# A change to a kernel

A Trainium2 kernel in raw Bass. Each change is traced through the code before it is run; then its result is given, and at the end why.

## The inputs

From the reference program:

~~~python
D_MODEL = 1024
BATCH = 1
SEQ = 1024
DEPTH = 1
DEC_BATCH = 8
DEC_SEQ = 4
PAST_LEN = 256
PAGE_SIZE = 128
N_META = 16
ATT_WIDTH = D_MODEL // 2
POOL_WIDTH = D_MODEL - ATT_WIDTH
N_ATT_HEADS = 4
HEAD_DIM = ATT_WIDTH // N_ATT_HEADS
QK_DIM = HEAD_DIM // 2
ROPE_DIM = QK_DIM // 4
ROPE_THETA = 500000.0
POOL_WINDOWS = (2, 4, 8, 16)
N_POOL_GROUPS = len(POOL_WINDOWS)
POOL_GROUP_DIM = POOL_WIDTH // N_POOL_GROUPS
POOL_STATE = max(POOL_WINDOWS) - 1
IN_WIDTH = 3 * ATT_WIDTH + POOL_WIDTH
N_KEYS = 128
N_EXPERTS = N_KEYS * N_KEYS
PEER_HEADS = 8
PEER_QDIM = 256
PEER_HALF = PEER_QDIM // 2
PEER_TOPK = 16
PEER_BLOCK = 128
Q_BLOCK = 128
EPS = 1e-6
NEG = -1e30
kernel_name = 'hymba_diffattn_pool_peer_step'
_drawn_inputs = setup_inputs
def setup_inputs(seed: int = 0) -> dict:
    key = jax.random.key(seed)
    ks = jax.random.split(key, 26)
    f32 = jnp.float32
    n_pages = PAST_LEN // PAGE_SIZE
    n_pool = (DEC_BATCH * n_pages * 5) // 4
    nrm = lambda k, s, sc: jax.random.normal(k, s, f32) * sc
    gain = lambda k, s: 1.0 + 0.05 * jax.random.normal(k, s, f32)
    perm = jax.random.permutation(ks[5], n_pool)[:DEC_BATCH * n_pages]
    return {
        'x_prompt': nrm(ks[0], (BATCH, SEQ, D_MODEL), 1.0),
        'x_sample': nrm(ks[1], (DEC_BATCH, DEC_SEQ, D_MODEL), 1.0),
        'cache_k': nrm(ks[2], (DEPTH, n_pool, PAGE_SIZE, N_ATT_HEADS, 2 * QK_DIM), 1.0),
        'cache_v': nrm(ks[3], (DEPTH, n_pool, PAGE_SIZE, N_ATT_HEADS, HEAD_DIM), 1.0),
        'state_pool': nrm(ks[4], (DEPTH, DEC_BATCH, POOL_STATE, POOL_WIDTH), 1.0),
        'page_table': perm.reshape(DEC_BATCH, n_pages).astype(jnp.int32),
        'meta_tokens': nrm(ks[6], (N_META, D_MODEL), 1.0),
        'norm1_g': gain(ks[7], (DEPTH, D_MODEL)),
        'w_in': nrm(ks[8], (DEPTH, D_MODEL, IN_WIDTH), D_MODEL ** -0.5),
        'q_norm_g': gain(ks[9], (DEPTH, QK_DIM)),
        'k_norm_g': gain(ks[10], (DEPTH, QK_DIM)),
        'lambda_q1': nrm(ks[11], (DEPTH, QK_DIM), 0.1),
        'lambda_k1': nrm(ks[12], (DEPTH, QK_DIM), 0.1),
        'lambda_q2': nrm(ks[13], (DEPTH, QK_DIM), 0.1),
        'lambda_k2': nrm(ks[14], (DEPTH, QK_DIM), 0.1),
        'subln_g': gain(ks[15], (DEPTH, HEAD_DIM)),
        'w_pool': nrm(ks[16], (DEPTH, N_POOL_GROUPS, POOL_GROUP_DIM, POOL_GROUP_DIM), POOL_GROUP_DIM ** -0.5),
        'b_pool': nrm(ks[17], (DEPTH, N_POOL_GROUPS, POOL_GROUP_DIM), 0.02),
        'pool_scale': gain(ks[18], (DEPTH, POOL_WIDTH)),
        'w_out': nrm(ks[19], (DEPTH, D_MODEL, D_MODEL), D_MODEL ** -0.5),
        'norm2_g': gain(ks[20], (DEPTH, D_MODEL)),
        'w_query': nrm(ks[21], (DEPTH, D_MODEL, PEER_HEADS * PEER_QDIM), D_MODEL ** -0.5),
        'sub_keys': nrm(ks[22], (DEPTH, PEER_HEADS, 2, N_KEYS, PEER_HALF), PEER_HALF ** -0.5),
        'w_u': nrm(ks[23], (DEPTH, N_EXPERTS, D_MODEL), D_MODEL ** -0.5),
        'w_v': nrm(ks[24], (DEPTH, N_EXPERTS, D_MODEL), 0.3),
    }
def setup_inputs(seed=0):
    import zlib
    import numpy as np
    out = dict(_drawn_inputs(seed))
    spreads = {}
    factors = {'b_pool': 3.407}
    for name, (base, spread) in spreads.items():
        noise = np.random.default_rng([zlib.crc32(name.encode()), seed]).standard_normal(out[name].shape)
        drawn = base * np.exp(spread * noise) if base else spread * noise
        out[name] = __import__('jax').numpy.asarray(drawn.astype(out[name].dtype))
    for name, factor in factors.items():
        out[name] = (out[name] * factor).astype(out[name].dtype)
    return out
~~~

## The kernel

This version passes the check below. Parts that the changes do not touch are left out, as marked.

~~~python
import math
from contextlib import ExitStack
import concourse.bass as bass
from concourse import mybir
import numpy as np
F32 = mybir.dt.float32
BF16 = mybir.dt.bfloat16
I32 = mybir.dt.int32
U32 = mybir.dt.uint32
ALU = mybir.AluOpType
ACT = mybir.ActivationFunctionType
AX = mybir.AxisListType
P = 128
D = 1024
DC = D // P
# ... lines 16 to 20 left out
INW = 3 * ATT + 512
META = 16
SEQ = 1024
SEQS = 8
NEW = 4
PAST = 256
# ... lines 27 to 29 left out
LAST = TILES - 1
TAIL = META + SEQ - LAST * P
ROWS8 = TAIL + SEQS * NEW
KEYS = LAST * P
KTW = KEYS + ROWS8
WINDOWS = (2, 4, 8, 16)
STATE = 15
PH = 8
NK = 128
TOPK = 16
GROUPS = 2 * PH
# ... lines 41 to 47 left out
SW = PAST + ROWS8
FOLD = 64
ROWSF = FOLD + ROWS8
TOPU = 10
# ... lines 52 to 56 left out
class Plan:
# ... lines 58 to 61 left out
    sample_out = sample0 + samplew * SEQS // GRP
# ... lines 63 to 65 left out
    x1 = project + 2 * DC
# ... lines 67 to 69 left out
    take = (route + DC, route + 2 * DC, route + 3 * DC, route + 4 * DC)
    top = take[0] + 1
    gate = top + 4 * TOPU
# ... lines 73 to 80 left out
    def __call__(self, sem, more=1):
# ... lines 82 to 84 left out
        for sem, n in self.count.items():
            self.eng.sem_inc(sem, -n)
        self.count = {}
def build(nc, x, xT, g1T, w_in, gqk, cs, mt, mst, state, w_pool, b_poolT, scaleT, wqT, skT, g2T, g2b, lams,
          rows01, w_out, subT, mask, mext, msam, ktc, vc, pages, wuv, iota,
          y_all, k_all, v_all, p_last, state_old):
    with ExitStack() as ctx:
# ... lines 92 to 95 left out
        def sem(name):
            return ctx.enter_context(nc.semaphore(name))
        sam_dram = nc.dram_tensor("sam_dram", [P, ATT], F32).ap()
        qp_dram = nc.dram_tensor("qp_dram", [TILES, P, 1024], F32).ap()
        big1 = sb("big1", 16384)
        big2 = sb("big2", 16384)
        KT = sb("KT", HEADS * KTW)
        V = sb("V", TILES * ATT)
        work = sb("work", 4096)
        h2c = sb("h2c", D)
        g2w = sb("g2w", D)
        maskw = sb("maskw", 512)
        qpw = sb("qpw", 1024)
        slot5 = sb("slot5", 2 * D)
        ext = sb("ext", 2 * ROWS8 + P)
        emask = sb("emask", ROWS8)
        ident = sb("ident", P)
        fold_id = sb("fold_id", ROWS8)
        diag = sb("diag", SLOTS * P)
        idx_n = sb("idx_n", PICKS, I32)
        idx_c = sb("idx_c", PICKS, I32)
        gate_n = sb("gate_n", PICKS)
        gate_c = sb("gate_c", PICKS)
        dots = sb("dots", SLOTS)
        gel = sb("gel", SLOTS)
        amp = sb("amp", SLOTS)
# ... lines 122 to 128 stand in the diff
        att = maskw
        w_route = big2[:, :].rearrange("p (c n) -> p c n", c=DC)
        KT3 = KT[:, :].rearrange("p (h n) -> p h n", h=HEADS)
        V3 = V[:, :].rearrange("p (t n) -> p t n", t=TILES)
        def part(lo, n):
            return big2[:, lo:lo + n]
        hxT = [part(0, 1024), part(1024, 1024)]
        hx = [part(2048, 1024), part(3072, 1024)]
        hqk = [part(4096, 1024), part(5120, 1024)]
        hsq = part(6144, 1024)
        hgqk = part(7168, 1024)
        hp = [part(8192, 512), part(8704, 512)]
        hdT = part(9216, 512)
        hqp = [part(9728, 1024), part(10752, 1024)]
        hmt = [part(11776, 1024), part(12800, 1024)]
        hcs = [part(13824, ROPE), part(13840, ROPE)]
        hwp = part(13856, 512)
        hst = part(14368, 512)
        hmst = part(14880, 512)
        hrope = part(15392, 512)
        hg1 = part(15904, DC)
        e0, e1, aT, x1n = (work[:, a:a + 1024] for a in (0, 1024, 2048, 3072))
        scores = work[:, 0:2048].rearrange("p (g n) -> p g n", g=GROUPS)
        cand = work[:, 0:2048].rearrange("p (h n) -> p h n", h=PH)
        onehot = work[:, 0:2048].rearrange("p (h k j) -> p h k j", h=PH, k=TOPK)
        skT_sb = work[:, 0:2048].rearrange("p (j n) -> p j n", j=GROUPS)
        qT = qpw[:, 0:512].rearrange("p (h n) -> p h n", h=HEADS)
        pyT = qpw[:, 512:1024].rearrange("p (g n) -> p g n", g=HEADS)
        sv = qpw[:, 0:256].rearrange("p (g k) -> p g k", g=GROUPS)
        si = qpw[:, 256:512].bitcast(U32).rearrange("p (g k) -> p g k", g=GROUPS)
        sif = qpw[:, 512:768].rearrange("p (g k) -> p g k", g=GROUPS)
# ... lines 160 to 164 left out
        sam = big1[:, 8192:16384]
# ... lines 166 to 169 left out
        msam_sb = [sam[:, 3008 + SW * g:3008 + SW * (g + 1)] for g in range(SEQS // GRP)]
# ... lines 171 to 189 left out
        Y = pb("Y", 1024)
        S0 = pb("S0", 1024)
        S1 = pb("S1", 1024)
        T = pb("T", 512)
        O = pb("O", 512)
        S = [S0, S1]
        zbank = [Y[:, 0:512], Y[:, 512:1024], S0[:, 0:512], S0[:, 512:1024]]
# ... lines 197 to 200 left out
        pe_own, act_own, dve_own, pool_own = sem("pe_own"), sem("act_own"), sem("dve_own"), sem("pool_own")
        c_w_in = [sem(f"c_w_in{c}") for c in range(DC)]
# ... lines 203 to 205 left out
        c_pe = sem("c_pe")
        c_sp = sem("c_sp")
        ident_pe, ident_act = sem("ident_pe"), sem("ident_act")
        eps_ready = sem("eps_ready")
        p0_ready = sem("p0_ready")
        x_in = [sem("x_in0"), sem("x_in1")]
        xT_in = [sem("xT_in0"), sem("xT_in1")]
        mt_in = [sem("mt_in0"), sem("mt_in1")]
        cs_in = [sem("cs_in0"), sem("cs_in1")]
        in_free = sem("in_free")
        xg_ready = sem("xg_ready")
        z_ready = sem("z_ready")
        z_free = sem("z_free")
        sq_ready = sem("sq_ready")
        r1_ready = sem("r1_ready")
        qk_raw = sem("qk_raw")
        ss16_ready, rs16_ready = sem("ss16_ready"), sem("rs16_ready")
        qk_ready = sem("qk_ready")
        k_store = sem("k_store")
        v_store = sem("v_store")
        qp_store = sem("qp_store")
        stored = sem("stored")
        qk_free = sem("qk_free")
        p_ready = sem("p_ready")
        qTp_ready, qTp_free = sem("qTp_ready"), sem("qTp_free")
# ... lines 231 to 238 stand in the diff
        folded = sem("folded")
        route_w = sem("route_w")
        wo_in, wo_ready = sem("wo_in"), sem("wo_ready")
        lam_ready, lam_done = sem("lam_ready"), sem("lam_done")
        a_over = sem("a_over")
        x1n_free = sem("x1n_free")
        mask_in = sem("mask_in")
        qp_in = sem("qp_in")
        x1_in = sem("x1_in")
        s_free = sem("s_free")
        s_ready = sem("s_ready")
        nm_ready, exp_ready = sem("nm_ready"), sem("exp_ready")
        a_ready, a_used = sem("a_ready"), sem("a_used")
        t_free, t_ready = sem("t_free"), sem("t_ready")
        t_evac = sem("t_evac")
        o_ready, o_free = sem("o_ready"), sem("o_free")
        att_raw = sem("att_raw")
        ss4_ready, rs4_ready = sem("ss4_ready"), sem("rs4_ready")
        att_ready = sem("att_ready")
        proj_ready = sem("proj_ready")
        x1_ready, x1_sq = sem("x1_ready"), sem("x1_sq")
# ... lines 260 to 282 left out
        def tile_rows(t):
            return P if not isinstance(t, int) or t < LAST else ROWS8
        @block.sync
        def _(sp):
            n = Counter(sp)
            def head_load(t, par):
                sp.wait_ge(in_free, n(in_free))
                sp.dma_start(hxT[par], xT[t]).then_inc(xT_in[par], 16)
                sp.dma_start(hx[par], x[t]).then_inc(x_in[par], 16)
                sp.dma_start(hcs[par], cs[t]).then_inc(cs_in[par], 16)
                sp.dma_start(hmt[par], mt[t]).then_inc(mt_in[par], 16)
            def head_store(t, par):
                r = tile_rows(t)
                sp.wait_ge(k_store, n(k_store))
                sp.dma_start(k_all[t][0:r, :], hqk[par][0:r, 512:1024]).then_inc(stored, 16)
                sp.wait_ge(v_store, n(v_store))
                sp.dma_start(v_all[t][0:r, :], V3[0:r, t, :]).then_inc(stored, 16)
                if r < P:
                    sp.dma_start(p_last, hp[par][0:r, :]).then_inc(stored, 16)
                sp.wait_ge(qp_store, n(qp_store, 2))
                sp.dma_start(qp_dram[t], hqp[par]).then_inc(stored, 16)
                sp.wait_ge(stored, n(stored, 64 if r < P else 48))
                sp.sem_inc(qk_free, 1)
# ... lines 306 to 313 stand in the diff
                    sp.dma_start(g2c, g2T).then_inc(c_dve, 16)
                    sp.dma_start(subc, subT).then_inc(c_dve, 16)
                    sp.dma_start(r01, rows01).then_inc(c_dve, 16)
                    sp.dma_start(emask[:, :], mext).then_inc(c_dve, 16)
# ... lines 318 to 328 stand in the diff
            n.settle()
            with sp.Fori(0, LAST // 2) as j:
                head_load(2 * j + 1, 1)
                head_store(2 * j, 0)
# ... lines 333 to 345 stand in the diff
                sp.dma_start(qpw[:, :], qp_dram[t]).then_inc(qp_in, 16)
            def x_load(t):
                sp.wait_ge(x1n_free, n(x1n_free))
                sp.dma_start(x1n, x[t]).then_inc(x1_in, 16)
            def sample_load():
                for g in range(SEQS // GRP):
                    sp.dma_start(msam_sb[g], msam[g]).then_inc(sam_in, 16)
                sp.dma_start(sam_q.rearrange("p h n -> p (h n)"), qp_dram[LAST][:, 0:512]).then_inc(sam_in, 16)
                for i in range(2 * SEQS):
                    g, what, b = i // (2 * GRP), (ktc, vc)[i // GRP % 2], i % GRP
                    sp.wait_ge(kv_free, n(kv_free))
                    for j in range(PAGES):
                        at = (GRP * g + b) * PAGES + j
                        page = sp.value_load(pt[0:1, at:at + 1], min_val=0, max_val=ktc.shape[0] - 1)
                        sp.dma_start(sam_kv[i % 2][:, j * 512:(j + 1) * 512], what[page]).then_inc(kv_in[i % 2], 16)
                sp.wait_ge(sam_store, n(sam_store))
                sp.dma_start(sam_dram, sam_o).then_inc(stored, 16)
                sp.wait_ge(stored, n(stored, 16))
                sp.sem_inc(sam_stored, 1)
            def y_out(t):
                r = tile_rows(t)
                sp.wait_ge(y_store, n(y_store))
                sp.dma_start(y_all[t][0:r, :], (aT if r == P else e0)[0:r, :]).then_inc(stored, 16)
                sp.wait_ge(stored, n(stored, 16))
# ... lines 370 to 375 stand in the diff
            with sp.Fori(0, LAST - 1) as t:
                x_load(t + 1)
                a_load(t + 2)
                y_out(t)
                n.settle()
            x_load(LAST)
            sp.wait_ge(add_free, n(add_free))
            sp.dma_start(add_o, sam_dram).then_inc(add_in, 16)
            y_out(LAST - 1)
            y_out(LAST)
        @block.gpsimd
        def _(pool):
            n = Counter(pool)
            pool.memset(ident[:, :], 0.0).then_inc(pool_own, 1)
            pool.memset(hp[1], 0.0).then_inc(p0_ready, 1)
            pool.wait_ge(pool_own, n(pool_own))
            pool.affine_select(out=ident[:, :], in_=ident[:, :], compare_op=ALU.not_equal, fill=1.0,
                               base=0, pattern=[[-1, P]], channel_multiplier=1).then_inc(pool_own, 1)
            pool.wait_ge(pool_own, n(pool_own))
            pool.memset(fold_id[:, :], 0.0).then_inc(pool_own, 1)
            pool.wait_ge(pool_own, n(pool_own))
# ... lines 397 to 400 left out
            pool.sem_inc(ident_pe, 1)
# ... lines 402 to 404 left out
            def head(par):
                pool.wait_ge(xT_in[par], n(xT_in[par], 16))
                v = hxT[par].rearrange("p (c n) -> p c n", c=DC)
                pool.tensor_tensor(v, v, hg1.unsqueeze(2).to_broadcast([P, DC, P]), ALU.mult).then_inc(pool_own, 1)
# ... lines 409 to 412 left out
                head(1)
                n.settle()
            head(0)
            pool.sem_inc(head_over, 1)
            n.settle()
            def gather(r, steps):
                for k in range(steps):
                    if k == 0:
                        pool.wait_ge(idx_lo, n(idx_lo))
                    if k == PICKS // 2:
                        pool.wait_ge(idx_hi, n(idx_hi))
                    pool.wait_ge(slot_free[SLOT[k]], n(slot_free[SLOT[k]]))
                    pool.indirect_dma_start(ring[SLOT[k]][0:r, :], None, wuv,
                                            bass.IndirectOffsetOnAxis(ap=idx_c[0:r, k:k + 1], axis=0)
                                            ).then_inc(landed[SLOT[k]], 16)
                n.settle()
            with pool.Fori(0, LAST):
                gather(P, PICKS)
            gather(ROWSF, PICKS // 2)
        @block.tensor
        def _(pe):
# ... lines 434 to 448 stand in the diff
                mm.then_inc(qTp_ready, 1)
                pe.wait_ge(kTp_free, n(kTp_free))
                for h in range(HEADS):
                    mm = pe.transpose(kTp[:, h * P:(h + 1) * P], hqk[par][:, 512 + h * P:512 + (h + 1) * P], ident[:, :])
# ... lines 453 to 458 stand in the diff
                    mm = pe.matmul(dTp[:, s], hp[1 - par][:, s], hmt[par][:, 512 + g * P:512 + (g + 1) * P],
                                   start=False, stop=not last)
                    if last:
                        r = SEQS * STATE
                        mm = pe.matmul(dTp[:, s], hst[0:r, s], hmst[0:r, s], start=False, stop=True)
                mm.then_inc(dTp_ready, 1)
                pe.wait_ge(dT_ready, n(dT_ready))
                pe.wait_ge(py_free, n(py_free))
                for g in range(4):
# ... lines 468 to 478 stand in the diff
            with pe.Fori(1, LAST // 2):
                head(0)
# ... lines 481 to 487 stand in the diff
                if j % 4 == 0:
                    pe.wait_ge(wq_in[j // 4], n(wq_in[j // 4], 16))
                pe.wait_ge(fold_free, n(fold_free))
                bank = S[j % 2]
                for c in range(DC):
                    mm = pe.matmul(bank[:, c * P:(c + 1) * P], wqT_sb[:, j, c * P:(c + 1) * P], skT_sb[:, j, :],
# ... lines 494 to 500 stand in the diff
                c, m = divmod(u, 2)
                r = slice(QK * c, QK * c + QK)
                if h == 0 and u == 0:
                    pe.wait_ge(qp_in, n(qp_in, 16))
                if u == 0:
                    pe.wait_ge(s_free, n(s_free))
                mm = pe.matmul(S[c][:, m * 512:(m + 1) * 512], qT[r, h, :], KT3[r, h, m * 512:(m + 1) * 512],
                               start=True, stop=True)
                if m == 1 and not last:
                    mm.then_inc(s_ready, 1)
                if u == 3 and last:
                    pe.wait_ge(t_free, n(t_free))
                    for c in range(2):
                        r = slice(QK * c, QK * c + QK)
                        pe.matmul(T[:, c * ROWS8:(c + 1) * ROWS8], qT[r, h, :], KT3[r, h, KEYS:KTW],
                                  start=True, stop=True).then_inc(pe_own, 1)
                        pe.wait_ge(pe_own, n(pe_own))
                    pe.sem_inc(s_ready, 2)
            def flip(m, last):
                if m == 2:
                    if last:
# ... lines 522 to 527 left out
                for i in range(4):
                    b = 4 * m + i
                    mm = pe.transpose(T[:, i * P:(i + 1) * P], e0[:, b * P:(b + 1) * P], ident[:, :])
                mm.then_inc(t_ready, 1)
            def values(h, u, last):
# ... lines 533 to 537 left out
                for b in (2 * u, 2 * u + 1):
                    mm = pe.matmul(O[:, h * P:(h + 1) * P], aT[:, b * P:(b + 1) * P], V3[:, b, h * P:(h + 1) * P],
                                   start=(b == 0), stop=(b == LAST - 1) and not last, skip_group_check=True)
                if u == 3 and last:
                    mm = pe.matmul(O[:, h * P:(h + 1) * P], exT[0:ROWS8, :], V3[0:ROWS8, LAST, h * P:(h + 1) * P],
                                   start=False, stop=True, skip_group_check=True)
                if u == 3 and h == HEADS - 1:
                    mm.then_inc(o_ready, 1)
            def sample_scores(b):
# ... lines 547 to 549 left out
                for h in range(HEADS):
# ... lines 551 to 553 left out
                    for i in range(PAGES):
                        pe.matmul(sam_s[:, i * P:(i + 1) * P], w, sam_kv[b % 2][:, (i * HEADS + h) * P:(i * HEADS + h + 1) * P],
                                  start=a and i == 0, stop=z, skip_group_check=True)
                    mm = pe.matmul(sam_s[:, PAST:SW], w, KT3[:, h, KEYS:KTW], start=False, stop=z,
                                   skip_group_check=True)
                mm.then_inc(qz_free, 1)
# ... lines 560 to 565 left out
            def sample_values(b):
                pe.wait_ge(qz_ready, n(qz_ready))
                pe.wait_ge(kv_in[b % 2], n(kv_in[b % 2], 32))
                for h in range(HEADS):
                    z = b == SEQS - 1
                    for i in range(PAGES + 1):
# ... lines 572 to 576 left out
                        mm = pe.matmul(sam_y[:, h * P:(h + 1) * P], w, v, start=(b == 0 and h == 0 and i == 0),
                                       stop=z and i == PAGES, skip_group_check=True)
                mm.then_inc(qz_free, 1)
            def flip_att():
                pe.wait_ge(att_ready, n(att_ready))
                pe.wait_ge(t_free, n(t_free))
                for h in range(HEADS):
                    mm = pe.transpose(T[:, h * P:(h + 1) * P], att[:, h * P:(h + 1) * P], ident[:, :])
                mm.then_inc(t_ready, 1)
            def project(u):
# ... lines 587 to 591 left out
                mm = pe.matmul(S0[:, m * 512:(m + 1) * 512], lhs, w_out_sb[:, c, m * 512:(m + 1) * 512],
                               start=(c == 0), stop=(c == DC - 1), skip_group_check=True)
                if u == 2 * DC - 1:
                    mm.then_inc(proj_ready, 1)
            def flip_x1(m):
# ... lines 597 to 599 left out
                for i in range(4):
                    b = 4 * m + i
                    mm = pe.transpose(T[:, i * P:(i + 1) * P], x1n[:, b * P:(b + 1) * P], ident[:, :])
                mm.then_inc(t_ready, 1)
            def route(u):
                q, c = divmod(u, DC)
# ... lines 606 to 608 left out
                mm = pe.matmul(route_bank[q], aT[:, c * P:(c + 1) * P], w_route[:, c, q * 512:(q + 1) * 512],
                               start=(c == 0), stop=(c == DC - 1), skip_group_check=True)
                if c == DC - 1:
                    mm.then_inc(route_ready, 1)
            def a_part(k, last=False, samples=False):
                at = Plan
# ... lines 615 to 621 left out
                if samples:
                    for g in range(SEQS // GRP):
# ... lines 624 to 633 left out
                if at.project <= k < at.project + 2 * DC:
# ... lines 635 to 638 left out
                if at.route <= k < at.route + 4 * DC:
                    route(k - at.route)
            def g_step(k, r, steps):
# ... lines 642 to 646 left out
                for m in range(2):
                    mm = pe.matmul(Y[0:w, m * 512:(m + 1) * 512], diag[0:r, s * P:s * P + w],
                                   ring[s][0:r, D + m * 512:D + (m + 1) * 512],
                                   start=(k == 0), stop=(k == steps - 1), skip_group_check=True)
                mm.then_inc(slot_free[s] if k < steps - 1 else y_ready, 1)
                if k == Plan.residual:
                    for m in range(2):
                        mm = pe.matmul(Y[0:w, m * 512:(m + 1) * 512], ident[:, 0:w], x1n[:, m * 512:(m + 1) * 512],
                                       start=False, stop=False, skip_group_check=True)
                    mm.then_inc(x1n_read, 1)
# ... lines 657 to 667 left out
            for k in range(PICKS // 2):
                g_step(k, ROWSF, PICKS // 2)
        @block.scalar
        def _(act):
            n = Counter(act)
            act.sem_inc(z_free, 4)
            act.sem_inc(qTp_free, 1)
            act.sem_inc(t_free, 1)
            act.sem_inc(o_free, 1)
            act.wait_ge(eps_ready, n(eps_ready))
            n.settle()
            def head(par, t):
                act.wait_ge(x_in[par], n(x_in[par], 16))
                act.activation(hx[par], hx[par], ACT.Square, accum_out=ss1).then_inc(act_own, 1)
                act.wait_ge(act_own, n(act_own))
                act.activation(rs1, ss1, ACT.Sqrt, scale=1.0 / D, bias=eps).then_inc(sq_ready, 1)
                act.wait_ge(r1_ready, n(r1_ready))
                act.wait_ge(qk_free, n(qk_free))
                for q in range(4):
                    act.wait_ge(z_ready, n(z_ready))
                    dst = [hqk[par][:, 0:512], hqk[par][:, 512:1024], V3[:, t, :], hp[par]][q]
# ... lines 689 to 694 stand in the diff
                        act.wait_ge(ss16_ready, n(ss16_ready))
                        act.activation(rs16, ss16, ACT.Sqrt, scale=1.0 / QK, bias=eps).then_inc(rs16_ready, 1)
                act.sem_inc(p_ready, 1)
                act.sem_inc(v_store, 1)
                act.wait_ge(qTp_ready, n(qTp_ready))
                act.activation(hqp[par][:, 0:512], qTp, ACT.Copy).then_inc(act_own, 1)
                act.wait_ge(act_own, n(act_own))
                act.sem_inc(qTp_free, 1)
                act.sem_inc(qp_store, 1)
                act.wait_ge(dTp_ready, n(dTp_ready))
                act.activation(hdT, dTp, ACT.Copy).then_inc(dT_ready, 1)
            with act.Fori(0, LAST // 2) as j:
                head(0, 2 * j)
                head(1, 2 * j + 1)
                n.settle()
            head(0, LAST)
            n.settle()
            act.wait_ge(lam_ready, n(lam_ready))
            act.activation(lamt[:, 2:4], lamt[:, 0:2], ACT.Exp).then_inc(lam_done, 1)
            act.sem_inc(head_over, 1)
            act.wait_ge(ident_act, n(ident_act))
# ... lines 716 to 732 left out
            def a_part(k, last=False, samples=False):
                at = Plan
# ... lines 735 to 744 left out
                if samples:
                    for g in range(SEQS // GRP):
# ... lines 747 to 808 left out
                act.activation(diag[0:r, s * P:s * P + w], (ident if r == P else fold_id)[0:r, 0:w], ACT.Copy,
                               scale=amp[0:r, s:s + 1]).then_inc(diag_ready, 1)
            for k in range(PICKS):
                a_part(k, samples=True)
            n.settle()
            with act.Fori(0, LAST - 1):
                for k in range(PICKS):
                    g_step(k, P)
                    a_part(k)
                n.settle()
            for k in range(PICKS):
                g_step(k, P)
                a_part(k, last=True)
            for k in range(PICKS // 2):
                g_step(k, ROWSF)
        @block.vector
        def _(dve):
            n = Counter(dve)
            dve.memset(eps, EPS).then_inc(dve_own, 1)
            dve.wait_ge(dve_own, n(dve_own))
            dve.sem_inc(eps_ready, 1)
            dve.sem_inc(in_free, 2)
            dve.sem_inc(qk_free, 2)
            dve.sem_inc(kTp_free, 1)
            dve.sem_inc(py_free, 1)
            dve.sem_inc(fold_free, 2)
            dve.sem_inc(s_free, 1)
# ... lines 836 to 842 stand in the diff
                                         in1=att[:, i * 128 + QK:(i + 1) * 128], scale=1.0, scalar=0.0,
# ... lines 844 to 849 stand in the diff
                dve.reciprocal(rs1, rs1).then_inc(r1_ready, 1)
                dve.wait_ge(qk_raw, n(qk_raw))
                qk = hqk[par]
                qk3 = qk.rearrange("p (g n) -> p g n", g=16)
                dve.tensor_tensor(hsq, qk, qk, ALU.mult).then_inc(dve_own, 1)
                dve.wait_ge(dve_own, n(dve_own))
                dve.tensor_reduce(ss16, hsq.rearrange("p (g n) -> p g n", g=16), AX.X, ALU.add).then_inc(ss16_ready, 1)
                dve.wait_ge(rs16_ready, n(rs16_ready))
                dve.reciprocal(rs16, rs16).then_inc(dve_own, 1)
                dve.wait_ge(dve_own, n(dve_own))
                dve.tensor_tensor(qk3, qk3, rs16.unsqueeze(2).to_broadcast([P, 16, QK]), ALU.mult)\
                    .then_inc(dve_own, 1)
                dve.wait_ge(dve_own, n(dve_own))
                dve.tensor_tensor(qk, qk, hgqk, ALU.mult).then_inc(dve_own, 1)
                dve.wait_ge(dve_own, n(dve_own))
                dve.wait_ge(cs_in[par], n(cs_in[par], 16))
                a, b = qk3[:, :, 0:HALF], qk3[:, :, HALF:ROPE]
                cos = hcs[par][:, 0:HALF].unsqueeze(1).to_broadcast([P, 16, HALF])
                sin = hcs[par][:, HALF:ROPE].unsqueeze(1).to_broadcast([P, 16, HALF])
                tmp = [hrope[:, i * 128:(i + 1) * 128].rearrange("p (g n) -> p g n", g=16) for i in range(4)]
                for to, u, w in zip(tmp, (a, b, b, a), (cos, sin, cos, sin)):
                    dve.tensor_tensor(to, u, w, ALU.mult).then_inc(dve_own, 1)
                dve.wait_ge(dve_own, n(dve_own, 4))
                dve.tensor_tensor(a, tmp[0], tmp[1], ALU.subtract).then_inc(dve_own, 1)
                dve.tensor_tensor(b, tmp[2], tmp[3], ALU.add).then_inc(dve_own, 1)
                dve.wait_ge(dve_own, n(dve_own, 2))
                dve.sem_inc(qk_ready, 1)
                dve.sem_inc(k_store, 1)
                dve.wait_ge(kTp_ready, n(kTp_ready))
                w = P if not isinstance(t, int) or t < LAST else ROWS8
                dve.tensor_copy(KT3[:, :, bass.ds(t * P, w)],
                                kTp.rearrange("p (h n) -> p h n", h=HEADS)[:, :, 0:w]).then_inc(dve_own, 1)
                dve.wait_ge(dve_own, n(dve_own))
                dve.sem_inc(kTp_free, 1)
                dve.wait_ge(py_ready, n(py_ready))
                for g in range(4):
                    dve.tensor_scalar(hqp[par][:, 512 + g * P:512 + (g + 1) * P], pyp[:, g * P:(g + 1) * P],
# ... lines 887 to 893 stand in the diff
                head(1, 2 * j + 1)
                n.settle()
            head(0, LAST)
            dve.wait_ge(head_over, n(head_over, 4))
            for j in range(GROUPS):
                dve.wait_ge(fold_ready, n(fold_ready))
                dve.tensor_tensor(w_route[:, :, j * P:(j + 1) * P],
                                  S[j % 2][:, :].rearrange("p (c n) -> p c n", c=DC),
# ... lines 902 to 907 stand in the diff
            dve.wait_ge(dve_own, n(dve_own))
            dve.tensor_scalar(coef[:, 1:2], lamt[:, 0:1], -LAM_INIT, None, ALU.add).then_inc(dve_own, 1)
            dve.wait_ge(dve_own, n(dve_own))
            dve.memset(coef[:, 0:1], 1.0).then_inc(dve_own, 1)
            dve.tensor_copy(coef[:, 2:3], r01[:, 0:1]).then_inc(dve_own, 1)
            dve.tensor_tensor(coef[:, 3:4], coef[:, 1:2], r01[:, 0:1], ALU.mult).then_inc(dve_own, 1)
            dve.scalar_tensor_tensor(scoef, r01[:, 2:3], coef[:, 1:2], r01[:, 1:2], ALU.mult, ALU.add)\
                .then_inc(dve_own, 1)
            dve.wait_ge(dve_own, n(dve_own, 4))
            dve.wait_ge(wo_in, n(wo_in, 16))
            for c in range(HEADS):
                dve.tensor_scalar(w_out_sb[:, c, :], w_out_sb[:, c, :], subc, 1.0 - LAM_INIT, ALU.mult, ALU.mult)\
                    .then_inc(dve_own, 1)
            dve.wait_ge(dve_own, n(dve_own, HEADS))
            dve.sem_inc(wo_ready, 1)
            n.settle()
            def scale_mask(h, c, last):
                if c == 0:
                    if h == 0:
                        dve.wait_ge(mask_in, n(mask_in, 16))
                    else:
# ... lines 929 to 966 left out
            def sample(k, g, s):
                for i in range(GRP):
                    b = GRP * g + i
                    if k == s + 2 * i:
                        if b == 0:
                            dve.wait_ge(sam_in, n(sam_in, 16 * (SEQS // GRP + 1)))
# ... lines 973 to 1091 left out
            def a_part(k, last=False, samples=False):
                at = Plan
# ... lines 1094 to 1100 left out
                if samples:
                    for g in range(SEQS // GRP):
# ... lines 1103 to 1136 left out
                if at.top <= k < at.top + 4 * TOPU:
                    top_part(*divmod(k - at.top, TOPU))
# ... lines 1139 to 1144 left out
                if k == at.gate + 2:
# ... lines 1146 to 1153 left out
                    dve.sem_inc(a_over, 1)
            def promote_lo(last=False):
                half = slice(0, PICKS // 2)
                dve.tensor_copy(idx_c[:, half], idx_n[:, half]).then_inc(dve_own, 1)
                dve.wait_ge(dve_own, n(dve_own))
                if last:
                    dve.tensor_copy(idx_c[FOLD:ROWSF, half], idx_n[0:ROWS8, PICKS // 2:]).then_inc(dve_own, 1)
                    dve.wait_ge(dve_own, n(dve_own))
                dve.sem_inc(idx_lo, 1)
# ... lines 1163 to 1184 left out
                    dve.sem_inc(dot_ready, 1)
            def finish(r, last_slot):
                dve.wait_ge(y_ready, n(y_ready))
                dve.sem_inc(slot_free[last_slot], 1)
                dve.tensor_copy((aT if r == P else e0)[0:r, :], Y[0:r, :]).then_inc(dve_own, 1)
                dve.wait_ge(dve_own, n(dve_own))
                dve.sem_inc(y_free, 1)
                dve.sem_inc(y_store, 1)
            def g_rest(t, last):
                for k in range(EARLY, PICKS):
                    g_step(t, k, P)
                    if k == Plan.x1n_free:
                        dve.wait_ge(x1n_read, n(x1n_read))
                        dve.sem_inc(x1n_free, 1)
                    a_part(k, last)
                    if k == Plan.promote:
                        promote_lo(last)
            def turn(t, last):
                promote(last)
                for k in range(EARLY):
                    g_step(t, k, ROWSF if last else P)
# ... lines 1206 to 1212 stand in the diff
            n.settle()
            with dve.Fori(0, LAST - 1) as t:
                g_rest(t, False)
                turn(t + 1, False)
                n.settle()
            g_rest(LAST - 1, True)
            turn(LAST, True)
            for k in range(EARLY, PICKS // 2):
                g_step(LAST, k, ROWSF)
            finish(ROWS8, SLOT[PICKS // 2 - 1])
def rotary_table():
    pos = np.zeros(TILES * P)
    pos[:META + SEQ] = np.arange(META + SEQ)
    pos[META + SEQ:LAST * P + ROWS8] = PAST + np.arange(SEQS * NEW) % NEW
    inv = (np.float32(500000.0) ** (-np.arange(0, ROPE, 2, dtype=np.float32) / ROPE)).astype(np.float32)
    ang = (pos.astype(np.float32)[:, None] * inv[None, :]).astype(np.float64)
    return np.concatenate([np.cos(ang), np.sin(ang)], 1).astype(np.float32).reshape(TILES, P, ROPE)
def pool_tables():
    cur = np.zeros((TILES, P, 2, 4, P), np.float32)
    old = np.zeros((SEQS, STATE, 4, P), np.float32)
    for g, w in enumerate(WINDOWS):
# ... lines 1234 to 1239 left out
        for b in range(SEQS):
            for s in range(NEW):
                p = TAIL + NEW * b + s
                for q in range(s - w + 1, s + 1):
                    if q >= 0:
                        cur[LAST, TAIL + NEW * b + q, 0, g, p] += 1.0 / w
                    else:
                        old[b, STATE + q, g, p] += 1.0 / w
                cur[LAST, p, 0, g, p] -= 1
    return cur.reshape(TILES, P, 1024), old.reshape(SEQS * STATE, 512)
def masks(bf16):
# ... lines 1251 to 1257 left out
    sample = np.full((SEQS // GRP, P, SW), NEG, np.float32)
    sample[:, :, :PAST] = 0
    for g in range(SEQS // GRP):
# ... lines 1261 to 1265 left out
def kernel(x_prompt, x_sample, cache_k, cache_v, state_pool, page_table, meta_tokens, norm1_g, w_in,
           q_norm_g, k_norm_g, lambda_q1, lambda_k1, lambda_q2, lambda_k2, subln_g, w_pool, b_pool,
           pool_scale, w_out, norm2_g, w_query, sub_keys, w_u, w_v):
# ... lines 1269 to 1271 left out
    a = {k: np.asarray(v) for k, v in dict(
        x_prompt=x_prompt, x_sample=x_sample, cache_k=cache_k, cache_v=cache_v, state_pool=state_pool,
        page_table=page_table, meta_tokens=meta_tokens, norm1_g=norm1_g, w_in=w_in, q_norm_g=q_norm_g,
        k_norm_g=k_norm_g, lambda_q1=lambda_q1, lambda_k1=lambda_k1, lambda_q2=lambda_q2,
        lambda_k2=lambda_k2, subln_g=subln_g, w_pool=w_pool, b_pool=b_pool, pool_scale=pool_scale,
        w_out=w_out, norm2_g=norm2_g, w_query=w_query, sub_keys=sub_keys, w_u=w_u, w_v=w_v).items()}
# ... lines 1278 to 1284 left out
    mt, mst = pool_tables()
# ... lines 1286 to 1291 left out
    ins = dict(
        x=x,
        xT=x.reshape(TILES, P, DC, P).transpose(0, 3, 2, 1).reshape(TILES, P, D),
        g1T=a["norm1_g"].reshape(DC, P).T,
        w_in=a["w_in"][0].reshape(DC, P, INW),
        gqk=np.concatenate([wide(np.tile(a["q_norm_g"], 8)), wide(np.tile(a["k_norm_g"], 8))], 1),
        cs=rotary_table(), mt=mt, mst=mst,
        state=a["state_pool"][0].reshape(SEQS * STATE, 512),
        w_pool=a["w_pool"][0].transpose(1, 0, 2).reshape(P, 512),
        b_poolT=a["b_pool"][0].T, scaleT=a["pool_scale"].reshape(4, P).T,
        wqT=a["w_query"][0].T.reshape(GROUPS, P, D),
        skT=a["sub_keys"][0].reshape(GROUPS, NK, P).transpose(2, 0, 1),
        g2T=a["norm2_g"].reshape(DC, P).T, g2b=wide(a["norm2_g"]),
        lams=np.concatenate([wide(a[k]) for k in ("lambda_q1", "lambda_k1", "lambda_q2", "lambda_k2")], 1),
        rows01=rows01, w_out=a["w_out"][0], subT=a["subln_g"].reshape(P, 1),
# ... lines 1307 to 1309 left out
        pages=a["page_table"].reshape(1, -1),
# ... lines 1311 to 1313 left out
    outs = dict(y_all=(TILES, P, D), k_all=(TILES, P, 512), v_all=(TILES, P, 512), p_last=(ROWS8, 512),
                state_old=(SEQS, STATE - NEW, 512))
# ... lines 1316 to 1327 left out
    return (y[META:n_p].reshape(1, SEQ, D), y[n_p:n_all].reshape(SEQS, NEW, D),
            k[:n_p].reshape(1, 1, n_p, HEADS, P), v[:n_p].reshape(1, 1, n_p, HEADS, P),
            p_new[TAIL - STATE:TAIL].reshape(1, 1, STATE, 512),
            k[n_p:n_all].reshape(1, SEQS, NEW, HEADS, P), v[n_p:n_all].reshape(1, SEQS, NEW, HEADS, P),
            np.concatenate([res["out_state_old"], p_new[TAIL:].reshape(SEQS, NEW, 512)], 1)[None])
~~~

## The check

Each version is built for the chip and then run in the instruction-level simulator with its race detector on. The run must end, and the outputs must be finite and agree with the reference within bounds. A version can fail by a data race, a semaphore race, a deadlock, NaN or inf, wrong values, a read of memory that it has not written, or a refusal by the build. The simulator fills memory that was never written with NaN and refuses most reads of bytes that still belong to an earlier tile.

## Change 1, to the kernel above

~~~diff
--- before.py
+++ after.py
@@ -122,7 +122,7 @@
         iota16 = sb("iota16", TOPK)
         sm = sb("sm", P)
         pt = sb("pt", SEQS * PAGES, I32)
-        w_in_sb = big1[:, :].rearrange("p (c n) -> p c n", c=DC)
+        w_in_sb = big1[:, :].rearrange("p (q c n) -> p q c n", q=4, c=DC)
         wqT_sb = big1[:, :].rearrange("p (j n) -> p j n", j=GROUPS)
         w_out_sb = big1[:, 0:8192].rearrange("p (c n) -> p c n", c=DC)
         ring = [big1[:, 8192 + 2048 * i:8192 + 2048 * (i + 1)] for i in range(4)] + [slot5[:, :]]
@@ -231,8 +231,7 @@
         kTp_ready, kTp_free = sem("kTp_ready"), sem("kTp_free")
         dTp_ready, dT_ready = sem("dTp_ready"), sem("dT_ready")
         py_ready, py_free = sem("py_ready"), sem("py_free")
-        pe_done = sem("pe_done")
-        head_pe = sem("head_pe")
+        w_in_free = sem("w_in_free")
         head_over = sem("head_over")
         wq_in = [sem(f"wq_in{i}") for i in range(4)]
         fold_ready, fold_free = sem("fold_ready"), sem("fold_free")
@@ -306,8 +305,8 @@
             sp.dma_start(hg1, g1T).then_inc(c_pool, 16)
             head_load(0, 0)
             for c in range(DC):
-                sp.dma_start(w_in_sb[:, c, :], w_in[c]).then_inc(c_w_in[c], 16)
-                if c == 1:
+                sp.dma_start(w_in_sb[:, :, c, :], w_in[c].rearrange("p (q n) -> p q n", q=4)).then_inc(c_w_in[c], 16)
+                if c == 3:
                     sp.dma_start(hgqk, gqk).then_inc(c_dve, 16)
                     sp.dma_start(bpT, b_poolT).then_inc(c_dve, 16)
                     sp.dma_start(scT, scaleT).then_inc(c_dve, 16)
@@ -318,11 +317,11 @@
                     sp.dma_start(att[:, 0:256], lams).then_inc(c_dve, 16)
                     sp.dma_start(g2w[:, :], g2b).then_inc(c_dve, 16)
                     sp.dma_start(iota16[:, :], iota).then_inc(c_dve, 16)
-                    sp.dma_start(hwp, w_pool).then_inc(c_pe, 16)
-                    sp.dma_start(hst[0:SEQS * STATE, :], state).then_inc(c_pe, 16)
-                    sp.dma_start(hmst[0:SEQS * STATE, :], mst).then_inc(c_pe, 16)
-                    sp.dma_start(skT_sb, skT).then_inc(c_pe, 16)
-                    sp.dma_start(pt[0:1, :], pages).then_inc(c_sp, 16)
+            sp.dma_start(hwp, w_pool).then_inc(c_pe, 16)
+            sp.dma_start(hst[0:SEQS * STATE, :], state).then_inc(c_pe, 16)
+            sp.dma_start(hmst[0:SEQS * STATE, :], mst).then_inc(c_pe, 16)
+            sp.dma_start(skT_sb, skT).then_inc(c_pe, 16)
+            sp.dma_start(pt[0:1, :], pages).then_inc(c_sp, 16)
             sp.dma_start(state_old, state.rearrange("(b j) n -> b j n", b=SEQS)[:, NEW:STATE, :]).then_inc(stored, 16)
             sp.wait_ge(stored, n(stored, 16))
             sp.wait_ge(c_sp, n(c_sp, 16))
@@ -333,13 +332,12 @@
                 head_load(2 * j + 2, 0)
                 head_store(2 * j + 1, 1)
                 n.settle()
+            for q in range(4):
+                sp.wait_ge(w_in_free, n(w_in_free))
+                sp.dma_start(wqT_sb[:, 4 * q:4 * q + 4, :], wqT[4 * q:4 * q + 4].rearrange("j p n -> p j n"))\
+                    .then_inc(wq_in[q], 16)
             head_store(LAST, 0)
             sp.sem_inc(head_over, 1)
-            sp.wait_ge(head_pe, n(head_pe))
-            for j in range(0, GROUPS, 4):
-                sp.dma_start(wqT_sb[:, j:j + 4, :], wqT[j:j + 4].rearrange("j p n -> p j n")).then_inc(wq_in[j // 4], 16)
-            sp.wait_ge(folded, n(folded))
-            sp.dma_start(w_out_sb, w_out.rearrange("(c p) n -> p c n", p=P)).then_inc(wo_in, 16)
             def a_load(t):
                 sp.wait_ge(a_over, n(a_over))
                 sp.dma_start(mask_sb, mask[t]).then_inc(mask_in, 16)
@@ -370,6 +368,9 @@
                 sp.sem_inc(y_stored, 1)
             a_load(0)
             x_load(0)
+            sp.wait_ge(folded, n(folded))
+            sp.dma_start(w_out_sb, w_out.rearrange("(c p) n -> p c n", p=P)).then_inc(wo_in, 16)
+            sp.wait_ge(folded, n(folded))
             sample_load()
             a_load(1)
             n.settle()
@@ -434,15 +435,25 @@
             n = Counter(pe)
             def head(par, first=False, last=False):
                 pe.wait_ge(xg_ready, n(xg_ready))
-                for q in range(4):
-                    pe.wait_ge(z_free, n(z_free))
+                if first:
+                    pe.wait_ge(z_free, n(z_free, 4))
                     for c in range(DC):
-                        if first and q == 0:
-                            pe.wait_ge(c_w_in[c], n(c_w_in[c], 16))
-                        mm = pe.matmul(zbank[q], hxT[par][:, c * P:(c + 1) * P],
-                                       w_in_sb[:, c, q * 512:(q + 1) * 512], start=(c == 0), stop=(c == DC - 1))
-                    mm.then_inc(z_ready, 1)
+                        pe.wait_ge(c_w_in[c], n(c_w_in[c], 16))
+                        for q in range(4):
+                            mm = pe.matmul(zbank[q], hxT[par][:, c * P:(c + 1) * P], w_in_sb[:, q, c, :],
+                                           start=(c == 0), stop=(c == DC - 1), skip_group_check=True)
+                            if c == DC - 1:
+                                mm.then_inc(z_ready, 1)
+                else:
+                    for q in range(4):
+                        pe.wait_ge(z_free, n(z_free))
+                        for c in range(DC):
+                            mm = pe.matmul(zbank[q], hxT[par][:, c * P:(c + 1) * P], w_in_sb[:, q, c, :],
+                                           start=(c == 0), stop=(c == DC - 1))
+                        mm.then_inc(z_ready, 1)
                 pe.wait_ge(qk_ready, n(qk_ready))
+                if first:
+                    pe.wait_ge(ident_pe, n(ident_pe))
                 pe.wait_ge(qTp_free, n(qTp_free))
                 for h in range(HEADS):
                     mm = pe.transpose(qTp[:, h * P:(h + 1) * P], hqk[par][:, h * P:(h + 1) * P], ident[:, :])
@@ -453,6 +464,9 @@
                 mm.then_inc(kTp_ready, 1)
                 pe.wait_ge(p_ready, n(p_ready))
                 pe.wait_ge(mt_in[par], n(mt_in[par], 16))
+                if first:
+                    pe.wait_ge(p0_ready, n(p0_ready))
+                    pe.wait_ge(c_pe, n(c_pe, 64))
                 for g in range(4):
                     s = slice(g * P, (g + 1) * P)
                     pe.matmul(dTp[:, s], hp[par][:, s], hmt[par][:, s], start=True, stop=False)
@@ -468,11 +482,6 @@
                     s = slice(g * P, (g + 1) * P)
                     mm = pe.matmul(pyp[:, s], hwp[:, s], hdT[:, s], start=True, stop=True)
                 mm.then_inc(py_ready, 1)
-                pe.wait_ge(pe_done, n(pe_done))
-                pe.sem_inc(in_free, 1)
-            pe.wait_ge(ident_pe, n(ident_pe))
-            pe.wait_ge(p0_ready, n(p0_ready))
-            pe.wait_ge(c_pe, n(c_pe, 64))
             head(0, first=True)
             head(1)
             n.settle()
@@ -481,7 +490,6 @@
                 head(1)
                 n.settle()
             head(0, last=True)
-            pe.sem_inc(head_pe, 1)
             pe.sem_inc(head_over, 1)
             n.settle()
             for j in range(GROUPS):
@@ -494,7 +502,6 @@
                                    start=True, stop=True)
                 mm.then_inc(fold_ready, 1)
             pe.wait_ge(route_w, n(route_w))
-            pe.sem_inc(folded, 1)
             pe.wait_ge(wo_ready, n(wo_ready))
             n.settle()
             def scores_of(h, u, last):
@@ -689,6 +696,8 @@
                     act.activation(dst, zbank[q], ACT.Copy, scale=rs1).then_inc(act_own, 1)
                     act.wait_ge(act_own, n(act_own))
                     act.sem_inc(z_free, 1)
+                    if isinstance(t, int):
+                        act.sem_inc(w_in_free, 1)
                     if q == 1:
                         act.sem_inc(qk_raw, 1)
                     if q == 2:
@@ -836,7 +845,6 @@
             dve.sem_inc(kv_free, 2)
             dve.sem_inc(y_stored, 2)
             dve.sem_inc(x1n_free, 1)
-            dve.sem_inc(a_over, 1)
             dve.wait_ge(c_dve, n(c_dve, 10 * 16))
             for i in range(2):
                 dve.tensor_tensor_reduce(out=att[:, i * 128:i * 128 + QK], in0=att[:, i * 128:i * 128 + QK],
@@ -844,6 +852,7 @@
                                          op0=ALU.mult, op1=ALU.add, accum_out=lamt[:, i:i + 1]).then_inc(dve_own, 1)
                 dve.wait_ge(dve_own, n(dve_own))
             dve.sem_inc(lam_ready, 1)
+            dve.sem_inc(a_over, 1)
             n.settle()
             def head(par, t):
                 dve.wait_ge(sq_ready, n(sq_ready))
@@ -887,7 +896,7 @@
                                       bpT[:, g:g + 1], scT[:, g:g + 1], ALU.add, ALU.mult).then_inc(dve_own, 1)
                 dve.wait_ge(dve_own, n(dve_own, 4))
                 dve.sem_inc(py_free, 1)
-                dve.sem_inc(pe_done, 1)
+                dve.sem_inc(in_free, 1)
                 dve.sem_inc(qp_store, 1)
             with dve.Fori(0, LAST // 2) as j:
                 head(0, 2 * j)
@@ -902,6 +911,8 @@
                                   g2c.unsqueeze(2).to_broadcast([P, DC, P]), ALU.mult).then_inc(dve_own, 1)
                 dve.wait_ge(dve_own, n(dve_own))
                 dve.sem_inc(fold_free, 1)
+                if j % (GROUPS // 2) == GROUPS // 2 - 1:
+                    dve.sem_inc(folded, 1)
             dve.sem_inc(route_w, 1)
             dve.wait_ge(lam_done, n(lam_done))
             dve.tensor_tensor(lamt[:, 0:1], lamt[:, 3:4], lamt[:, 2:3], ALU.subtract).then_inc(dve_own, 1)
@@ -1206,7 +1217,8 @@
                 finish(P, SLOT[PICKS - 1])
             for k in range(PICKS):
                 a_part(k, samples=True)
-            promote_lo()
+                if k == Plan.top + 2 * TOPU:
+                    promote_lo()
             promote()
             for k in range(EARLY):
                 g_step(0, k, P)
~~~

### Trace

1. Hunks in order.
- `w_in_sb` becomes `p q c n` over big1.
- `pe_done` and `head_pe` go, and `w_in_free` comes.
- The w_in DMAs are strided, and the constant DMAs move to c == 3 or after the loop.
- SP loads wqT per quarter on `w_in_free`, before `head_store(LAST, 0)`.
- The w_out load moves after `a_load(0)` and `x_load(0)`, with two `folded` waits.
- PE's first head is c-major, with its constant waits inside. The `pe_done` wait, the PE `in_free` increment and the PE `folded` increment go.
- ACT increments `w_in_free` for an int t.
- DVE delays `a_over`, increments `in_free` itself and increments `folded` twice.
- `promote_lo` moves into the sample loop.

2. Shapes. INW = 1536 + 512 = 2048. `w_in_sb[:, :, c, :]` is [128, 4, 512] and the source `(q n)`, q=4, is [128, 4, 512]. Quarter q covers big1 columns 4096q to 4096q+4095, and `wqT_sb[:, 4q:4q+4, :]` covers the same columns. Partitions stay in dim 0 on both sides, as the Trainium skill's DMA page requires of the SBUF side.

3. Can wqT overwrite weights still in use? TILES gives LAST = 8. ACT's loop passes 2*j and 2*j+1, which are not ints, so only `head(0, LAST)` increments `w_in_free`, four times. Each follows `wait_ge(z_ready)` and the evacuation of quarter q. PE's eight matmuls of that quarter come before the z_ready increment, and matmuls complete in program order. SP waits 1, 2, 3, 4, so q=3 touches 12288 to 16383 only after its last reader. The load for tile 8 was issued at j=3, so nothing there waits on a later SP instruction.

4. First head. PE waits z_free ≥ 4, which ACT supplied. At c=0 the four starts go to Y low, Y high, S0 low and S0 high. These are four 2 KiB banks, so no start clears another open group. c=1 to 6 accumulate, and c=7 raises z_ready at q=0,1,2,3 in order. ACT reads zbank[0] while PE ends zbank[1], a different bank. The second head waits z_free 5 to 8, one for each evacuation. Each `c_w_in[c]` is waited once before its slab.

5. Moved constants. `ident_pe` is waited before the first transpose. `p0_ready` precedes the first read of hp[1]. ACT overwrites hp[1] only after head(1)'s z_ready, which PE issues after that wait, so the memset stays ordered. c_pe has four DMAs, 64, waited before hst, hmst and hwp can be read. skT_sb comes later. c_dve still has ten DMAs against `10 * 16`.

6. in_free. It frees hx, hxT, hcs and hmt. DVE's increment follows `py_ready`, which follows PE's reads of hxT and hmt. It also follows `sq_ready` for ACT's hx read and DVE's own hcs reads. Pool's hxT write precedes xg_ready and PE. SP's reload is ordered without PE's increment.

7. What else did `pe.wait_ge(pe_done, ...)` order? DVE raised it after `kTp` had been copied and after the four reads of `pyp`. In the loop, the next PE head waits `kTp_free` before kTp and `py_free` before pyp. The dTp bank is covered because ACT's copy raises dT_ready before PE goes on, and ACT's copy of qTp precedes that. So tiles 0 to 7 hold.

8. Last head, tile 8. PE raises kTp_ready, waits p_ready (ACT) and mt_in, writes dTp, waits dT_ready (ACT) and py_free (DVE at tile 7), writes pyp and raises py_ready. It then does `sem_inc(head_over)`, settles and enters the fold. j=0 waits wq_in[0], whose DMA hangs on ACT's w_in_free, and fold_free ≥ 1. j=1 waits fold_free ≥ 2. DVE gave both units with `dve.sem_inc(fold_free, 2)` at the very start. Nothing PE waits for there follows DVE's tile-8 copy of kTp or its tile-8 reads of pyp. `head_over` is waited by DVE, not by PE.

9. Where does the fold write? `bank = S[j % 2]`: j=0 is S0, already evacuated since p_ready. j=1 fills all 1024 columns of S1, two banks. PSUM is Y 2, S0 2, S1 2, T 1, O 1, all eight banks, and zbank holds Y and S0. The views qTp, kTp, dTp and pyp, each 512 columns, are used beside zbank. If each has its own bank, they fill S1's two halves, T and O. The lines assigning them are left out. Any assignment that puts kTp or pyp in S1 leaves DVE's tile-8 read and PE's j=1 write unordered. Only kTp and pyp in exactly T and O avoids it. The old code was safe for every assignment, since PE waited for pe_done and wqT was loaded after head_pe.

10. Could time alone separate them? Eight fold matmuls at j=0 separate py_ready from S1's first write, but wq_in[0] can already be full and DVE may lag. No semaphore edge exists. The Trainium skill's PSUM page asks for a semaphore guard by bank × quadrant, and says a matmul racing a VectorE copy raises PSUM_COLLISION.

11. folded. DVE increments after j=7, when fold_ready ≥ 8 shows wqT 0 to 7 read, so w_out into big1 0 to 8191 is free. The second comes after j=15, before `sample_load` fills 8192 and up. DVE waits wo_in after the j loop, and SP needs only the first unit, so there is no cycle. `a_load(0)` needs a_over, now raised after DVE's lams reads in att. x1n is work 3072 to 4095 and skT_sb is work 0 to 2047, so they are disjoint.

12. promote_lo at top + 20. top_part q=0 and q=1 have run their ten steps each, the four heads that give picks 0 to 63. Pool may then gather into ring slots over sam. The gather also waits `slot_free`. Its first increments are not in the printed DVE or ACT prologues and stand in left-out lines, as does the waiter of sam_stored. This remains open.

13. Weighing. Most hand-offs close. The fault met first is the lost PE wait at the end of the last head: PE's fold into S1 against DVE's last read of kTp or pyp, which holds unless those two sit in T and O. The early gather over sam is a second, weaker possibility, also of the race kind. The forecast is a data race in PSUM.

Verdict before the run: it fails with a data race (chance of passing: 42 in 100).

### Result

The version failed with a data race.

~~~text
PsumBankConflict: PSUM bank conflict (core 0): PE WRITE(S1) and the earlier DVE READ(S1) both use PSUM bank 5, partitions 0-31, and nothing orders them: the earlier instruction is DVE instruction #154 and engine PE is only synchronized with DVE instructions through #153.
Prior Instruction I-6566 : DVE TensorCopy wait:S[kTp_ready]>=1 out=[dt.float32@KT_set+1024:[[4288, 128], [1072, 4], [1, 48]]] in=[dt.float32@S1_set+512:[[1024, 128], [128, 4], [1, 48]]]  update:S[dve_own]++1
Current Instruction I-1968 :  PE Matmult out=[dt.float32@S1_set+512:[[1024, 128], [1, 128]]] in=[dt.float32@work_set+128:[[4096, 128], [1, 128]], dt.float32@big1_set+1536:[[16384, 128], [1, 128]]] start_tensor_calc=True stop_tensor_calc=True tile_size=(128, 128) tile_position=(0, 0) 
~~~

## Trying a fix

Steps 8 to 10 found this fault. The DVE READ(S1), #154, at `S1_set+512` is tile 8's 48-column `kTp` copy; the PE WRITE(S1) is the fold's j=1, c=4 matmul. Removing `pe_done` left PE synchronized only through #153. PE needs DVE's tile-8 release before the fold.

~~~diff
--- before.py
+++ after.py
@@ -491,4 +491,5 @@
                 n.settle()
             head(0, last=True)
+            pe.wait_ge(py_free, n(py_free))
             pe.sem_inc(head_over, 1)
             n.settle()
~~~

DVE raises tile 8's `py_free` after both its `kTp` copy and its `pyp` reads, so the one wait orders every fold write after them. Nine waits met ten increments; now all ten are counted, and DVE needs only `py_ready`, already raised, so no cycle appears. The early `promote_lo()`, which may release gathers over `sam` through left-out `slot_free` lines, remains the main risk of a hidden race. Chance of passing: 77 in 100.

The patched version passed the check.

The run confirms that the `py_free` wait cures the fault with the change kept; the patched version was not run on a chip. The fold's j=0, which writes only S0, now waits too, so a possible overlap there is given up. The two `fold_free` units from DVE's prologue still guard nothing at first use; they could instead be given after DVE's last head.

## Why change 1 failed

The rule is the message's and that of the Trainium skill's PSUM page: order accesses by bank and quadrant. Before the change, the `pe_done` wait at the end of each head protected these lines, and hid that the first two `fold_free` units are given in the prologue.

On a chip an overlap would raise PSUM_COLLISION, and a late copy would read fold products as keys. Whether they overlap in time was not run.

The trace in hindsight. The forecast was right. Step 8 decided it, and step 7 rightly cleared tiles 0 to 7 through `kTp_free` and `py_free`.

Step 9 rested on left-out lines for the bank of `kTp`. The message supplies it: the upper half of S1. The location of `pyp` stays unprinted.

Step 12 left open an early gather over `sam`, resting on the unseen first `slot_free` increments and the unseen `top_part`. The patched version keeps the moved `promote_lo` and passed, so the simulator found no fault there. The same run shows none in the `w_in_free`, `in_free` and `folded` hand-offs.

To carry over. When a wait at the end of a loop body is removed because the next trip waits elsewhere, follow the last trip into the code after it: check that the first write by another engine to each reused PSUM bank and quadrant is ordered after the last read, directly or through a chain of waits. A unit given in a prologue gives no such order.
